# A change to a kernel

A Trainium2 kernel in Tile for eight cores. Each change is traced through the code before it is run; then its result is given, and at the end why.

## The inputs

From the reference program:

~~~python
D_MODEL = 1024
BATCH = 1
SEQ = 512
DEPTH = 2
CHUNK = 64
N_MIXERS = 4
Q_BLOCK = 128
EPS = 1e-6
SUBLN_EPS = 1e-5
NEG = -1e30
N_BUCKETS = 32
MAX_DISTANCE = 128
N_ATT_HEADS = 8
DA_HEADS = N_ATT_HEADS
DA_DIM = D_MODEL // (2 * DA_HEADS)
DA_VDIM = 2 * DA_DIM
CONV_WIDTH = 31
SA_HEADS = N_ATT_HEADS
SA_DIM = D_MODEL // SA_HEADS
SA_LATENT = 256
IDX_HEADS = 8
IDX_DIM = 64
TOPK_MAX = 256
SA_QBLOCK = 64
SA_IN = D_MODEL + SA_LATENT + IDX_HEADS * IDX_DIM + IDX_DIM + IDX_HEADS
SG_CHUNK = 128
SG_WIDTH = 2 * D_MODEL
SG_GROUPS = 8
FFN_DIM = 2816
FFN_CONV = 3
kernel_name = "hybrid_streaming_interleaved_trunk"
~~~

The reference program's inputs, by name, type and shape, before any split over the cores:

~~~text
x: bfloat16 [1, 512, 1024]
c: bfloat16 [1, 1024]
rel_table: bfloat16 [32, 8]
ada_w: bfloat16 [2, 1024, 6144]
ada_b: bfloat16 [2, 6144]
norm_g: bfloat16 [2, 2, 1024]
final_g: bfloat16 [1024]
da_w_in: bfloat16 [1, 1024, 3072]
da_lam: bfloat16 [1, 4, 64]
da_subln_g: bfloat16 [1, 128]
da_w_out: bfloat16 [1, 1024, 1024]
cv_w_pw1: bfloat16 [1, 1024, 2048]
cv_b_pw1: bfloat16 [1, 2048]
cv_w_dw: bfloat16 [1, 31, 1024]
cv_b_dw: bfloat16 [1, 1024]
cv_ln_g: bfloat16 [1, 1024]
cv_ln_b: bfloat16 [1, 1024]
cv_w_pw2: bfloat16 [1, 1024, 1024]
cv_b_pw2: bfloat16 [1, 1024]
sa_w_in: bfloat16 [0, 1024, 1864]
sa_kv_g: bfloat16 [0, 256]
sa_w_uk: bfloat16 [0, 256, 8, 128]
sa_w_uv: bfloat16 [0, 256, 8, 128]
sa_w_out: bfloat16 [0, 1024, 1024]
sg_w_in: bfloat16 [0, 1024, 4096]
sg_b_in: bfloat16 [0, 4096]
sg_ln_g: bfloat16 [0, 2048]
sg_ln_b: bfloat16 [0, 2048]
sg_w_s: bfloat16 [0, 8, 128, 128]
sg_b_s: bfloat16 [0, 8, 128]
sg_w_out: bfloat16 [0, 2048, 1024]
sg_b_out: bfloat16 [0, 1024]
ff_w_up: bfloat16 [2, 1024, 5632]
ff_w_dw: bfloat16 [2, 3, 5632]
ff_b_dw: bfloat16 [2, 5632]
ff_w_down: bfloat16 [2, 2816, 1024]
~~~

## The kernel

This version passes the check below. Parts that the changes do not touch are left out, as marked.

~~~python
import numpy as np
import concourse.bass as bass
from concourse import mybir
BF = mybir.dt.bfloat16
F32 = mybir.dt.float32
I32 = mybir.dt.int32
F16 = mybir.dt.float16
ACTF = mybir.ActivationFunctionType
OP = mybir.AluOpType
AX = mybir.AxisListType
GROUPS = [list(range(8))]
NEG = -1e30
LAM0 = 0.2
MW = (128, 128, 96)
def input_shard_spec():
    e = ("core_a", "core_b", "hbm")
    return {
        "rel_table": (None, e),
        "ff_w_down": (None, e, None),
        "cv_w_dw": (None, None, e),
        "cv_b_dw": (None, e),
    }
def _onehot():
    rel = np.arange(-511, 129)
    n = np.abs(rel)
    large = np.full_like(n, 8)
    for i, t in enumerate((12, 16, 23, 32, 46, 64, 91)):
        large = np.where(n >= t, 9 + i, large)
    b = np.where(n < 8, n, large) + np.where(rel > 0, 16, 0)
    oh = np.zeros((32, 640), np.float32)
    oh[b, np.arange(640)] = 1.0
    return oh
RS = 0.38420359
def kernel(tc, ins, outs):
# ... lines 35 to 39 left out
    fv_dram = nc.dram_tensor("fv_scratch", [1, 640], BF)
    eng = {mybir.EngineType.PE, mybir.EngineType.Activation, mybir.EngineType.DVE, mybir.EngineType.SP, mybir.EngineType.Pool}
    with tc.sbuf_pool(name="wp", bufs=1) as wp, tc.sbuf_pool(name="work", bufs=2) as sp, \
            tc.psum_pool(name="ps", bufs=5) as pp, tc.psum_pool(name="po", bufs=1) as pop, \
            tc.psum_pool(name="pb", bufs=2) as pbp, tc.manual_schedule(engines=eng):
        def load(dst, src):
            nc.sync.dma_start(out=dst, in_=src)
        def psum():
            return pp.tile([128, 512], F32, name="ps")
        def psumb(dt=BF):
            return pbp.tile([128, 1024], dt, name="pb")
        def bc(ap, n):
            return ap.unsqueeze(2).to_broadcast([ap.shape[0], ap.shape[1], n])
        def bck(ap):
            return ap.unsqueeze(1).to_broadcast([128, 8, ap.shape[1]])
        V_AB, V_NG, NV1 = 0, 12, 44
        abrow = wp.tile([12, 128], BF, name="abrow")
        ngrow = wp.tile([32, 128], BF, name="ngrow")
        crow = wp.tile([8, 128], BF, name="crow")
        load(crow[:], ins["c"][0].rearrange("(k p) -> k p", p=128))
        xt = wp.tile([128, 4, 1024], BF, name="xt")
        def load_x(i):
            load(xt[:, i], ins["x"][0, 128 * i:128 * i + 128])
        load_x(0)
        load_x(1)
        ada = [wp.tile([128, 8, 3, 256], BF, name=f"ada{l}") for l in range(2)]
        def load_ada(l, jj, k0):
            load(ada[l][:, k0:k0 + 4, jj, :],
                 ins["ada_w"][l, 128 * k0:128 * k0 + 512, bass.ds(pid * 256 + 2048 * jj, 256)]
                 .rearrange("(k p) c -> p k c", p=128))
# ... lines 70 to 74 left out
        tabc = wp.tile([32, 1], BF, name="tabc")
        oh = wp.tile([32, 640], BF, name="oh")
        win = wp.tile([128, 3, 8, 128], BF, name="win")
        def load_win(j, k0):
            load(win[:, j, k0:k0 + 4, :],
                 ins["da_w_in"][0, 128 * k0:128 * k0 + 512, bass.ds(pid * 128 + 1024 * j, 128)]
                 .rearrange("(k p) c -> p k c", p=128))
# ... lines 82 to 85 left out
        vrow2 = wp.tile([NV2, 128], BF, name="vrow2")
        sgrow = wp.tile([1, 128], BF, name="sgrow")
        lamr = wp.tile([128, 4, 64], BF, name="lamr")
        xo_row = wp.tile([64, 1024], BF, name="xo_row")
        drow = wp.tile([8, 2, 352], BF, name="drow")
        cwr = wp.tile([31, 128], BF, name="cwr")
        bm = wp.tile([128, 512], BF, name="bm")
        wout = wp.tile([128, 8, 1024], BF, name="wout")
        def load_bm():
            load(bm[:], bass.AP(fv_dram, 0, [[1, 128], [1, 512]]))
# ... lines 96 to 107 left out
            def one():
                if small:
                    load(*small.pop(0))
# ... lines 111 to 123 left out
        wup, wdn = [], []
        def ff_loads(l):
            up = wp.tile([128, 8, 2, 352], BF, name=f"wup{l}", tag=("wup0", "wout")[l])
            dn = wp.tile([128, 3, 1024], BF, name=f"wdn{l}", tag=("wdn0", "win")[l])
# ... lines 128 to 138 left out
        def pw2_loads():
            return [(pw2[0:1, r, 0:2], pw2[:, r], ins["cv_w_pw2"][0, 128 * r:128 * r + 128]) for r in range(8)]
        def batch(loads, n):
            nc.vector.memset(loads[0][0], 0.0)
            for _ in range(n):
                _, d, s_ = loads.pop(0)
                load(d, s_)
        pw1 = wp.tile([128, 8, 2, 128], BF, name="pw1")
        pw2 = wp.tile([128, 8, 1024], BF, name="pw2")
        def load_rest1():
            nc.vector.memset(ada[1][0:1, 0, 0, 0:2], 0.0)
            for jj in range(3):
                for k0 in (0, 4):
                    load_ada(1, jj, k0)
        def load_pw1():
            nc.vector.memset(pw1[0:1, 0, 0, 0:2], 0.0)
            for g in range(2):
                load(pw1[:, :, g], ins["cv_w_pw1"][0, :, bass.ds(pid * 128 + 1024 * g, 128)].rearrange("(k p) c -> p k c", p=128))
        warm = wp.tile([128, 256], BF, name="warm")
        nc.vector.memset(warm[:], 0.0)
        ident = wp.tile([128, 128], BF, name="ident")
        nc.gpsimd.memset(ident[:], 0.0)
        nc.gpsimd.affine_select(out=ident[:], in_=ident[:], compare_op=OP.not_equal, fill=1.0, base=0,
                                pattern=[[-1, 128]], channel_multiplier=1)
        identf = wp.tile([128, 128], F32, name="identf")
        nc.vector.tensor_copy(identf[:], ident[:])
        identh = wp.tile([128, 128], F16, name="identh")
        nc.vector.tensor_copy(identh[:], ident[:])
        nc.gpsimd.dma_start(out=tabc[:], in_=ins["rel_table"][:, :])
        nc.gpsimd.dma_start(out=oh[:], in_=oh_dram[:, :])
        nc.gpsimd.dma_start(out=ngrow[:], in_=ins["norm_g"][:, :, :].rearrange("l n (k p) -> (l n k) p", p=128))
        nc.gpsimd.dma_start(out=lamr[:], in_=ins["da_lam"][0].partition_broadcast(128))
        nc.gpsimd.dma_start(out=sgrow[:], in_=ins["da_subln_g"][:, :])
        anti = wp.tile([128, 128], BF, name="anti")
        nc.gpsimd.memset(anti[:], 0.0)
        nc.gpsimd.affine_select(out=anti[:], in_=anti[:], compare_op=OP.not_equal, fill=1.0, base=-127,
                                pattern=[[1, 128]], channel_multiplier=1)
        ones = wp.tile([128, 128], BF, name="ones")
# ... lines 177 to 179 left out
        epsr = wp.tile([128, 32], BF, name="epsr")
# ... lines 181 to 183 left out
        mhalf = wp.tile([128, 2], F32, name="mhalf")
        nc.vector.memset(mhalf[:], -0.5)
        def rpow(ms):
            r = sp.tile([128, 2], F32, name="rpow")
            nc.gpsimd.tensor_tensor(out=r[:], in0=ms, in1=mhalf[:], op=OP.pow)
            return r
        def warm_pe(n):
            if n == 0:
                return
            ps = psum()
            for _ in range(n):
                nc.tensor.matmul(ps[:, 0:256], warm[:, 0:128], warm[:], start=True, stop=True)
        warm_pe(7)
        pv = psumb()
        nc.tensor.transpose(pv[:, 0:8], crow[:], ident[:8, :8])
        cT = wp.tile([128, 8], F32, name="cT")
        nc.vector.tensor_copy(cT[:], pv[:, 0:8])
        cth = wp.tile([128, 8], F32, name="cth")
        nc.scalar.activation(cth[:], cT[:], ACTF.Tanh, scale=0.5)
        nc.vector.scalar_tensor_tensor(out=cth[:], in0=cth[:], scalar=1.0, in1=cT[:], op0=OP.add, op1=OP.mult)
        cact = wp.tile([128, 8], F16, name="cact")
        nc.vector.tensor_scalar(out=cact[:], in0=cth[:], scalar1=0.5, scalar2=None, op0=OP.mult)
        warm_pe(10)
        vT = wp.tile([128, NV1], F32, name="vT")
        def ab_cols():
            pv = psumb()
            nc.tensor.transpose(pv[:, 0:12], abrow[:], ident[:12, :12])
            nc.vector.tensor_copy(vT[:, 0:12], pv[:, 0:12])
        def ng_cols():
            pv = psumb()
            nc.tensor.transpose(pv[:, 0:32], ngrow[:], ident[:32, :32])
            nc.vector.tensor_scalar(out=vT[:, V_NG:NV1], in0=pv[:, 0:32], scalar1=RS, scalar2=None, op0=OP.mult)
        mods = {}
        def allgather(mine, every, pat, stream):
            with tc.collective(replica_groups=GROUPS, shared_outs=[every], sems=1, stream=stream) as cc:
                (r,) = cc.sems
                inc = cc.remote_dma_broadcast_einops(every, mine, remote_sem=r, repeat=pat)
                cc.wait_inc(r, inc, acquire=[every])
        cur = []
        def send_in(cc, sems, mine, every, **pat):
            incs = [cc.remote_dma_broadcast_einops(e, m, remote_sem=r, **pat) for r, m, e in zip(sems, mine, every)]
            for r, i, e in zip(sems, incs, every):
                cc.wait_inc(r, i, acquire=[e])
        class shared:
            def __init__(self, outs, n, stream):
                self.cm = tc.collective(replica_groups=GROUPS, shared_outs=outs, sems=n, stream=stream)
            def __enter__(self):
                cc = self.cm.__enter__()
                cur.append((cc, list(cc.sems)))
            def __exit__(self, *a):
                cur.pop()
                return self.cm.__exit__(*a)
        def allgather2(mine, every, pat, stream):
            n = len(mine)
            if cur:
                cc, sems = cur[-1]
                send_in(cc, [sems.pop(0) for _ in range(n)], mine, every, repeat=pat)
                return
            with tc.collective(replica_groups=GROUPS, shared_outs=every, sems=n, stream=stream) as cc:
                send_in(cc, cc.sems, mine, every, repeat=pat)
        def alltoall(mine, every, pat, stream):
            if cur:
                cc, sems = cur[-1]
                send_in(cc, [sems.pop(0)], [mine], [every], rearrange=pat)
                return
            with tc.collective(replica_groups=GROUPS, shared_outs=[every], sems=1, stream=stream) as cc:
                (r,) = cc.sems
                inc = cc.remote_dma_broadcast_einops(every, mine, remote_sem=r, rearrange=pat)
                cc.wait_inc(r, inc, acquire=[every])
        def ada_part(l, jjs, tag):
            n = len(jjs)
            ps = psum()
            for i, jj in enumerate(jjs):
                for a in range(2):
                    c0 = 2 * i + a
                    for k in range(8):
                        nc.tensor.matmul(ps[:, c0:c0 + 1], ada[l][:, k, jj, 128 * a:128 * a + 128], cact[:, k:k + 1],
                                         start=(k == 0), stop=(k == 7))
            return lambda: ada_send(l, jjs, tag, ps)
        def ada_send(l, jjs, tag, ps):
            n = len(jjs)
            mine = wp.tile([128, n, 2], F32, name=f"am{tag}")
            bias = vT[:, V_AB:V_AB + 12].rearrange("p (a x) -> p x a", a=2)[:, 3 * l + jjs[0]:3 * l + jjs[0] + n]
            nc.vector.tensor_tensor(out=mine[:], in0=ps[:, 0:2 * n].rearrange("p (j c) -> p j c", c=2), in1=bias, op=OP.add)
            ev = wp.tile([128, n, 16], F32, name=f"ae{tag}")
            allgather(mine[:], ev[:].rearrange("p j (r c) -> p j r c", c=2), "R p j c -> S p j R c", "ada")
            for i, jj in enumerate(jjs):
                mods[(l, 2 * jj)] = ev[:, i, 0:8]
                mods[(l, 2 * jj + 1)] = ev[:, i, 8:16]
        def gain(l, which):
            sc = mods[(l, 1 if which == 0 else 4)]
            a = wp.tile([128, 8], F32, name=f"gain{l}{which}")
            o = V_NG + (l * 2 + which) * 8
            nc.vector.scalar_tensor_tensor(out=a[:], in0=sc, scalar=1.0, in1=vT[:, o:o + 8], op0=OP.add, op1=OP.mult)
            return a[:]
        def rsq_steps(ms, n):
            y0 = sp.tile([128, n], F32, name=f"rs_y{n}")
            t = sp.tile([128, n], F32, name=f"rs_t{n}")
            v = sp.tile([128, n], F32, name=f"rs_v{n}")
            stt = nc.vector.scalar_tensor_tensor
            tt = nc.vector.tensor_tensor
            return v, [
                lambda: nc.vector.tensor_scalar(out=y0[:].bitcast(I32), in0=ms.bitcast(I32), scalar1=-0.5, scalar2=1597403007.0,
                                                op0=OP.mult, op1=OP.add),
                lambda: tt(out=t[:], in0=y0[:], in1=y0[:], op=OP.mult),
                lambda: tt(out=t[:], in0=t[:], in1=ms, op=OP.mult),
                lambda: stt(out=v[:], in0=t[:], scalar=-3.30390914, in1=t[:], op0=OP.add, op1=OP.mult),
                lambda: stt(out=v[:], in0=v[:], scalar=4.90667284, in1=y0[:], op0=OP.add, op1=OP.mult),
            ]
        def run(steps, fill=None):
            for st in steps:
                st()
                if fill:
                    fill.pop(0)()
            while fill:
                fill.pop(0)()
        def rsq(ms, n, fill=None):
            v, steps = rsq_steps(ms, n)
            run(steps[:1])
            run(steps[1:], fill)
            return v
        xo = [wp.tile([128, 8, 32], F32, name=f"xo{h}") for h in range(2)]
        def new_ht(nm):
            t = [wp.tile([128, 8, 258], F16, name=f"ht{nm}{h}", tag=f"ht{h}", bufs=2) for h in range(2)]
            nc.gpsimd.memset(t[0][:, :, 0:2], 0.0)
            return t
        xsq = {}
        def x_sq_a(h):
            ssq = wp.tile([128, 2], F32, name=f"xssq{h}")
            xsq[h] = ssq
            scr = sp.tile([128, 1024], BF, name="xscr", bufs=2)
            nc.scalar.activation(scr[:], xt[:, 2 * h], ACTF.Square, accum_out=ssq[:, 0:1])
            scr2 = sp.tile([128, 1024], BF, name="xscr", bufs=2)
            nc.vector.scalar_tensor_tensor(out=scr2[:], in0=xt[:, 2 * h + 1], scalar=1.0, in1=xt[:, 2 * h + 1],
                                           op0=OP.mult, op1=OP.mult, accum_out=ssq[:, 1:2])
        def x_sq_p():
            ssq = wp.tile([128, 2], F32, name="xssq1")
            xsq[1] = ssq
            scr = sp.tile([128, 1024], BF, name="xscr", bufs=2)
            nc.scalar.activation(scr[:], xt[:, 2], ACTF.Square, accum_out=ssq[:, 0:1])
        def x_sq_d():
            scr2 = sp.tile([128, 1024], BF, name="xscr", bufs=2)
            nc.vector.scalar_tensor_tensor(out=scr2[:], in0=xt[:, 3], scalar=1.0, in1=xt[:, 3],
                                           op0=OP.mult, op1=OP.mult, accum_out=xsq[1][:, 1:2])
        def x_sq_b(h, fill=()):
            ms = wp.tile([128, 2], F32, name=f"xms{h}")
            nc.vector.tensor_scalar(out=ms[:], in0=xsq[h][:], scalar1=1.0 / 1024, scalar2=1e-6, op0=OP.mult, op1=OP.add)
            r = rpow(ms[:])
            for f in fill:
                f()
            dgr = wp.tile([128, 2, 128], F16, name=f"dgr{h}")
            for i in range(2):
                nc.vector.tensor_scalar(out=dgr[:, i], in0=identh[:], scalar1=r[:, i:i + 1], scalar2=1.0 / RS,
                                        op0=OP.mult, op1=OP.mult)
            return dgr
        def x_tr(h, dgr):
            pss = []
            for kk in range(4):
                ps = psum()
                for k in range(2):
                    for i in range(2):
                        nc.tensor.matmul(ps[:, 256 * k + 128 * i:256 * k + 128 * i + 128],
                                         xt[:, 2 * h + i, 128 * (2 * kk + k):128 * (2 * kk + k) + 128], dgr[:, i],
                                         start=True, stop=True)
                pss.append(ps)
            return pss
        def x_ev(h, pss, ht, a1, s1, Ks=(0, 1, 2, 3, 4, 5, 6, 7)):
            for K in Ks:
                src = pss[K // 2][:, 256 * (K % 2):256 * (K % 2) + 256]
                dst = ht[h][:, K, 2:258]
                if K // 2 % 2 == 0:
                    nc.vector.tensor_scalar(out=dst, in0=src, scalar1=a1[:, K:K + 1], scalar2=s1[:, K:K + 1], op0=OP.mult, op1=OP.add)
                else:
                    nc.scalar.activation(dst, src, ACTF.Identity, bias=s1[:, K:K + 1], scale=a1[:, K:K + 1])
        qT = wp.tile([128, 512], F16, name="qT")
        kT = wp.tile([128, 512], F16, name="kT")
        vv = wp.tile([128, 4, 128], BF, name="vv")
        def qkv(h, ht, parts="qkv"):
            ht, o = ht[h], 2
            if "q" in parts:
                pq = psum()
                for k in range(8):
                    nc.tensor.matmul(pq[:, 0:256], win[:, 0, k], ht[:, k, o:o + 256], start=(k == 0), stop=(k == 7))
                nc.vector.tensor_scalar(out=qT[:, 256 * h:256 * h + 256], in0=pq[:, 0:256], scalar1=0.125, scalar2=None, op0=OP.mult)
            if "k" in parts:
                pk = psum()
                for k in range(8):
                    nc.tensor.matmul(pk[:, 0:256], win[:, 1, k], ht[:, k, o:o + 256], start=(k == 0), stop=(k == 7))
                nc.scalar.copy(kT[:, 256 * h:256 * h + 256], pk[:, 0:256])
            if "v" in parts:
                pvv = psum()
                for i in range(2):
                    for k in range(8):
# ... lines 377 to 379 left out
        oT = [wp.tile([128, 256], BF, name=f"oT{h}") for h in range(2)]
        oR = [wp.tile([128, 8, 32], BF, name=f"oR{h}") for h in range(2)]
        att = {}
        opsum = {}
        def lg(i):
            w = 128 * (i + 1)
            ps = [psum()[:, 0:w], psum()[:, 0:w]]
            for m in range(2):
                nc.tensor.matmul(ps[m], anti[:], bm[:, 384 - 128 * i:512], start=True, stop=False)
                nc.tensor.matmul(ps[m], qT[64 * m:64 * m + 64, 128 * i:128 * i + 128], kT[64 * m:64 * m + 64, 0:w],
                                 start=False, stop=True)
            sm = sp.tile([128, 2], F32, name="sm")
            nm = sp.tile([128, 2], F32, name="nm")
            es = []
            for m in range(2):
                nc.vector.tensor_reduce(out=nm[:, m:m + 1], in_=ps[m], axis=AX.X, op=OP.max, negate=True)
                e = sp.tile([128, 512], F16, name=f"e{m}")
                nc.scalar.activation(e[:, 0:w], ps[m], ACTF.Exp, bias=nm[:, m:m + 1], accum_out=sm[:, m:m + 1])
                es.append(e)
            att[i] = (es, sm)
        def sm2_parts(i):
# ... lines 401 to 403 left out
            def a():
                rs = sp.tile([128, 2], F32, name="rs")
                st["rs"] = rs
                nc.vector.reciprocal(rs[:], sm[:])
            def b():
                rs = st["rs"]
                nc.vector.tensor_tensor(out=rs[:, 1:2], in0=rs[:, 1:2], in1=nlam[:], op=OP.mult)
                p1 = sp.tile([128, 512], F16, name="p1")
                st["p1"] = p1
                nc.vector.tensor_scalar(out=p1[:, 0:w], in0=es[0][:, 0:w], scalar1=rs[:, 0:1], scalar2=None, op0=OP.mult)
            def c():
                p = sp.tile([128, 512], F16, name="p")
                nc.vector.scalar_tensor_tensor(out=p[:, 0:w], in0=es[1][:, 0:w], scalar=st["rs"][:, 1:2], in1=st["p1"][:, 0:w],
                                               op0=OP.mult, op1=OP.add)
                att[i] = p
            return [a, b, c]
        def sm2(i):
            for f in sm2_parts(i):
                f()
        def tp(i, wn=0):
            h, ii = i // 2, i % 2
            w = 128 * (i + 1)
            p = att[i]
            if ii == 0:
                opsum[h] = (pop.tile([128, 512], F32, name="po"), sp.tile([128, 2], F32, name="ossq"))
            ops, ossq = opsum[h]
            pb = psumb(F16)
            for kb in range(i + 1):
                nc.tensor.transpose(pb[:, 128 * kb:128 * kb + 128], p[:, 128 * kb:128 * kb + 128], identh[:])
            pT = sp.tile([128, 512], F16, name="pT")
            nc.scalar.copy(pT[:, 0:w], pb[:, 0:w])
            warm_pe(wn)
            for kb in range(i + 1):
                nc.tensor.matmul(ops[:, 128 * ii:128 * ii + 128], pT[:, 128 * kb:128 * kb + 128], vv[:, kb],
                                 start=(kb == 0), stop=(kb == i))
            scr = sp.tile([128, 128], BF, name="oscr")
            nc.scalar.activation(scr[:], ops[:, 128 * ii:128 * ii + 128], ACTF.Square, accum_out=ossq[:, ii:ii + 1])
        def subln(h, fill=None):
            ops, ossq = opsum[h]
            ms = sp.tile([128, 2], F32, name="oms")
            nc.vector.tensor_scalar(out=ms[:], in0=ossq[:], scalar1=1.0 / 128, scalar2=1e-5, op0=OP.mult, op1=OP.add)
            r = rpow(ms[:])
            for f in fill or ():
                f()
            on = sp.tile([128, 2, 128], F16, name="on")
            for ii in range(2):
                nc.vector.tensor_scalar(out=on[:, ii], in0=ops[:, 128 * ii:128 * ii + 128], scalar1=r[:, ii:ii + 1],
                                        scalar2=1.0 / RS, op0=OP.mult, op1=OP.mult)
            att["on"] = on
        def o_send(h):
            on = att["on"]
            pb = psumb(F16)
            for ii in range(2):
                nc.tensor.transpose(pb[:, 128 * ii:128 * ii + 128], on[:, ii], identh[:])
            nc.vector.tensor_scalar(out=oT[h][:], in0=pb[:, 0:256], scalar1=sg8[:, 0:1], scalar2=None, op0=OP.mult)
            alltoall(oT[h][:].rearrange("p (s j) -> p s j", s=8), oR[h][:], "R p S j -> S p R j", f"s{h}")
        def proj_tok(w, rhs, g, h):
            proj_ev(proj_mm(w, rhs), g, h)
        def proj_mm(w, rhs):
            ps = psum()
            for m in range(8):
                for r in range(8):
                    nc.tensor.matmul(ps[:, 32 * m:32 * m + 32], w[:, r, 128 * m:128 * m + 128], rhs[:, r],
                                     start=(r == 0), stop=(r == 7))
            return ps
        def proj_ev(ps, g, h):
            t = sp.tile([128, 8, 32], F32, name="rt")
            nc.vector.tensor_tensor(out=t[:], in0=ps[:, 0:256].rearrange("p (m j) -> p m j", m=8), in1=bc(g, 32), op=OP.mult)
            nc.vector.tensor_tensor(out=xo[h][:], in0=xo[h][:], in1=t[:], op=OP.add)
        nst = {}
        def norm_a(h, a):
            xa = sp.tile([128, 8, 32], F32, name="xa")
            nc.gpsimd.tensor_tensor(out=xa[:], in0=xo[h][:], in1=bc(a, 32), op=OP.mult)
            sq = sp.tile([128, 8, 32], BF, name="sq")
            nc.scalar.activation(sq[:], xo[h][:], ACTF.Square)
            nst[h] = (xa, sq)
        def norm_steps(h, s, dt=F16):
            xa, sq = nst[h]
            ps = psum()
            nc.tensor.matmul(ps[:, 0:32], ones[:], epsr[:], start=True, stop=False)
            for k in range(8):
                nc.tensor.matmul(ps[:, 0:32], ones[:], sq[:, k], start=False, stop=(k == 7))
            r, steps = rsq_steps(ps[:, 0:32], 32)
            dst = sp.tile([128, 8, 32], dt, name="hm")
            if s is None:
                steps.append(lambda: nc.vector.tensor_tensor(out=dst[:], in0=xa[:], in1=bck(r[:]), op=OP.mult))
            else:
                steps.append(lambda: nc.vector.tensor_tensor(out=xa[:], in0=xa[:], in1=bck(r[:]), op=OP.mult))
                steps.append(lambda: nc.vector.tensor_tensor(out=dst[:], in0=xa[:], in1=bc(s, 32), op=OP.add))
            return dst, steps
        def norm_b(h, s, name, dt=F16, fill=None):
            dst, steps = norm_steps(h, s, dt)
            run(steps[:1])
            run(steps[1:], fill)
            return dst
        def gather(h, s, ht, name, fill=None):
            run(gather_steps(h, s, ht, name), fill)
        def ht_halves(ht, h):
            return [ht[h][:, k:k + 4, 2:258].rearrange("p k (r j) -> p k r j", r=8) for k in (0, 4)]
        def gather_steps(h, s, ht, name):
            hm, steps = norm_steps(h, None if name == "B" else s)
            def send():
                if h == 1 and name != "B":
                    nc.gpsimd.tensor_copy(ht[1][:, :, 0:2], ht[0][:, :, 256:258])
                allgather2([hm[:, k:k + 4] for k in (0, 4)], ht_halves(ht, h),
                           "R p k j -> S p k R j", f"s{h}")
            return steps + [send]
        dT = wp.tile([128, 6, 8], F32, name="dT")
        cvs = {}
        def up(h, l, ht, q, defer=False, late=False):
            m, g = q // 2, q % 2
            mw = MW[m]
            if q == 0:
                cvs[("hid", h)] = wp.tile([128, 3, 256], BF, name=f"hid{h}")
            ps = psum()
            for k in range(8):
                nc.tensor.matmul(ps[:mw, 0:258], wup[l][:, k, g, 128 * m:128 * m + mw], ht[h][:, k, :],
                                 start=(k == 0), stop=(k == 7))
            t = sp.tile([128, 256], F32, name=f"cvt{g}")
            def fa():
                nc.scalar.activation(t[:mw], ps[:mw, 2:258], ACTF.Identity, bias=dT[:mw, q, 6 + l:7 + l],
                                     scale=dT[:mw, q, 3 * l + 2:3 * l + 3])
            if not late:
                fa()
            def f1():
                nc.vector.scalar_tensor_tensor(out=t[:mw], in0=ps[:mw, 1:257], scalar=dT[:mw, q, 3 * l + 1:3 * l + 2],
                                               in1=t[:mw], op0=OP.mult, op1=OP.add)
            def f2():
                o = sp.tile([128, 256], BF, name=f"cvo{g}")
                nc.vector.scalar_tensor_tensor(out=o[:mw], in0=ps[:mw, 0:256], scalar=dT[:mw, q, 3 * l:3 * l + 1],
                                               in1=t[:mw], op0=OP.mult, op1=OP.add)
                cvs[(h, q)] = o
            if late:
                return [fa, f1, f2]
            if defer:
                return [f1, f2]
            f1()
            f2()
        def silu(h, m):
            mw = MW[m]
            sg = sp.tile([128, 256], BF, name="sg")
            nc.scalar.activation(sg[:mw], cvs[(h, 2 * m)][:mw], ACTF.Silu)
            cvs[("sg", h, m)] = sg
        def hmul(h, m, pool=False):
            mw = MW[m]
            (nc.gpsimd if pool else nc.vector).tensor_tensor(out=cvs[("hid", h)][:mw, m], in0=cvs[("sg", h, m)][:mw], in1=cvs[(h, 2 * m + 1)][:mw], op=OP.mult)
        def down(h, l, g, part):
            hid = cvs[("hid", h)]
            if part == 0:
                cvs[("dn", h)] = ([psum() for _ in range(4)] if h and l else
                                  [pbp.tile([128, 512], F32, name="pb"), pbp.tile([128, 512], F32, name="pb"),
                                   pop.tile([128, 512], F32, name="po"), psum()])
                for m in range(8):
                    for kt in range(2):
                        nc.tensor.matmul(cvs[("dn", h)][m // 2][:, 256 * (m % 2):256 * (m % 2) + 256],
                                         wdn[l][:MW[kt], kt, 128 * m:128 * m + 128], hid[:MW[kt], kt],
                                         start=(kt == 0 and m % 2 == 0), stop=False)
                return
            pds = [wp.tile([128, 4, 256], BF, name=f"pd{h}{i}") for i in range(2)]
# ... lines 563 to 569 left out
        def new_rv(l, h):
            rvs = [wp.tile([128, 8, 128], BF, name=f"rv{l}{h}{i}", tag=f"rv{h}{i}") for i in range(2)]
            cvs[("rv", h)] = rvs
            return [r[:] for r in rvs]
        def down_ev(cc, sems, h, l, g, pds, rvs):
            hid = cvs[("hid", h)]
            for m in range(8):
                ps = cvs[("dn", h)][m // 2][:, 256 * (m % 2):256 * (m % 2) + 256]
                if m % 2 == 0:
                    for b in range(2):
                        nc.tensor.matmul(cvs[("dn", h)][m // 2][:, 256 * b:256 * b + 256],
                                         wdn[l][:MW[2], 2, 128 * (m + b):128 * (m + b) + 128],
                                         hid[:MW[2], 2], start=False, stop=(b == 1))
                dst = pds[m // 4][:, m % 4, :]
                if m // 2 % 2 == 0:
                    nc.vector.tensor_scalar(out=dst, in0=ps, scalar1=g[:, m:m + 1], scalar2=None, op0=OP.mult)
                else:
                    nc.scalar.activation(dst, ps, ACTF.Copy, scale=g[:, m:m + 1])
                if m % 4 == 3:
                    i = m // 4
                    send_in(cc, [sems.pop(0)], [pds[i][:].rearrange("p m (s j) -> p m s j", s=8)],
                            [rvs[i][:].rearrange("p r (m j) -> p r m j", m=4)], rearrange="R p m S j -> S p R m j")
        def sum_rv(h, a):
            rvs = cvs[("rv", h)]
            ps = psum()
            for i in range(2):
                for r in range(8):
                    nc.tensor.matmul(ps[:, 128 * i:128 * i + 128], ident[:], rvs[i][:, r], start=(r == 0), stop=(r == 7))
            nc.vector.tensor_tensor(out=xo[h][:], in0=ps[:, 0:256].rearrange("p (m j) -> p m j", m=8), in1=xo[h][:], op=OP.add)
            if a is not None:
                norm_a(h, a)
        def ups(h, l, ht, ms, flush=True):
            for m in ms:
                up(h, l, ht, 2 * m)
                if ("pend", h) in cvs:
                    hmul(h, cvs.pop(("pend", h)))
                up(h, l, ht, 2 * m + 1)
                silu(h, m)
                cvs[("pend", h)] = m
            if flush:
                hmul(h, cvs.pop(("pend", h)))
        gb = wp.tile([128, 542], BF, name="gb")
        cR = [wp.tile([128, 8, 32], BF, name=f"cR{h}") for h in range(2)]
        def conf_up(h, ht, mid=None):
            ht, o = ht[h], 2
            pa, pg = psum(), psum()
            for k in range(8):
                nc.tensor.matmul(pg[:, 0:256], pw1[:, k, 1], ht[:, k, o:o + 256], start=(k == 0), stop=(k == 7))
            if mid:
                mid[0]()
            t = sp.tile([128, 256], F32, name="glt", tag="cvt0")
            nc.scalar.activation(t[:], pg[:, 0:256], ACTF.Tanh, bias=cbias[:, 1:2], scale=0.5)
            for k in range(8):
                if k == 4 and mid:
                    mid[1]()
                nc.tensor.matmul(pa[:, 0:256], pw1[:, k, 0], ht[:, k, o:o + 256], start=(k == 0), stop=(k == 7))
            return [
                lambda: nc.vector.tensor_scalar(out=t[:], in0=t[:], scalar1=1.0, scalar2=None, op0=OP.add),
                lambda: nc.vector.scalar_tensor_tensor(out=gb[:, 30 + 256 * h:286 + 256 * h], in0=pa[:, 0:256],
                                                       scalar=cbias[:, 0:1], in1=t[:], op0=OP.add, op1=OP.mult),
            ]
        def conv(h, t0, t1, defer=False):
            if t0 == 0:
                cvs[("pc", h)] = pop.tile([128, 512], F32, name="po")
            pc = cvs[("pc", h)]
            for tap in range(t0, t1):
                nc.tensor.matmul(pc[:, 0:256], dg[:, tap], gb[:, 256 * h + tap:256 * h + tap + 256], start=(tap == 0), stop=(tap == 30))
            if t1 < 31:
                return
            cb = wp.tile([128, 256], BF, name=f"cb{h}")
            def tail():
                nc.vector.tensor_scalar(out=cb[:], in0=pc[:, 0:256], scalar1=vT2[:, V_BD:V_BD + 1], scalar2=None, op0=OP.add)
                conv_send(h, cb)
            if defer:
                return tail
            tail()
        def conv_send(h, cb):
            alltoall(cb[:].rearrange("p (s j) -> p s j", s=8), cR[h][:], "R p S j -> S p R j", f"s{h}")
        def add_pbg(h):
            nc.vector.tensor_tensor(out=xo[h][:], in0=xo[h][:], in1=bc(pbg[:], 32), op=OP.add)
        def ln_mm(h):
            sq = sp.tile([128, 8, 32], BF, name="sq")
            ps, ps2 = psum(), psum()
            xc = sp.tile([128, 8, 32], F32, name="xc")
            m2 = sp.tile([128, 32], F32, name="mu")
            xg = sp.tile([128, 8, 32], F32, name="xa")
            va = sp.tile([128, 32], F32, name="va")
            cvs[("ln", h)] = (xg, va)
            def mean():
                nc.scalar.activation(sq[:], cR[h][:], ACTF.Square)
                for k in range(8):
                    nc.tensor.matmul(ps[:, 0:32], ones[:], cR[h][:, k], start=(k == 0), stop=(k == 7))
                nc.scalar.activation(m2[:], ps[:, 0:32], ACTF.Square)
                nc.vector.tensor_tensor(out=xc[:], in0=cR[h][:], in1=bck(ps[:, 0:32]), op=OP.subtract)
                nc.gpsimd.tensor_tensor(out=xg[:], in0=xc[:], in1=bc(vT2[:, V_LG:V_LG + 8], 32), op=OP.mult)
            def var():
                for k in range(8):
                    nc.tensor.matmul(ps2[:, 0:32], ones[:], sq[:, k], start=(k == 0), stop=(k == 7))
            return mean, var, ps2, m2
        def ln_va(h, ps2, m2):
            va = cvs[("ln", h)][1]
            nc.vector.scalar_tensor_tensor(out=va[:], in0=ps2[:, 0:32], scalar=1e-6, in1=m2[:], op0=OP.add, op1=OP.subtract)
            nc.vector.tensor_scalar(out=va[:], in0=va[:], scalar1=1e-6, scalar2=None, op0=OP.max)
        def ln(h, fill=None):
            xg, va = cvs[("ln", h)]
            r, steps = rsq_steps(va[:], 32)
            steps.append(lambda: nc.vector.tensor_tensor(out=xg[:], in0=xg[:], in1=bck(r[:]), op=OP.mult))
            run(steps, fill)
            nc.vector.tensor_tensor(out=xg[:], in0=xg[:], in1=bc(vT2[:, V_LB:V_LB + 8], 32), op=OP.add)
            si = sp.tile([128, 8, 32], BF, name="si")
            nc.scalar.activation(si[:], xg[:], ACTF.Silu)
            cvs[("si", h)] = si
        def finish_steps(h):
            hf, steps = norm_steps(h, None, BF)
            cvs[("hf", h)] = hf
            return steps
        def finish_b(h):
            hf = cvs[("hf", h)]
            pb = psumb()
            for k in range(8):
                nc.tensor.transpose(pb[:32, 128 * k:128 * k + 128], hf[:, k], ident[:])
            fos = [wp.tile([32, 512], BF, name=f"fo{h}{i}") for i in range(2)]
            nc.vector.tensor_copy(fos[0][:], pb[:32, 0:512])
            nc.scalar.copy(fos[1][:], pb[:32, 512:1024])
            finish_c(h, fos)
        def new_fr(h, n):
            w = 1024 // n
            cvs[("fr", h)] = [wp.tile([32, 8, w], BF, name=f"fr{h}{i}", tag=(("pw2", "pw1"), ("ada0", "ada1", "oh", "bm"))[h][i])
                              for i in range(n)]
            return cvs[("fr", h)]
        def finish_c(h, fos):
            n = len(fos)
            w = 1024 // n
            frs = cvs.get(("fr", h)) or new_fr(h, n)
            allgather2([f[:] for f in fos], [f[:] for f in frs], "R p f -> S p R f", f"s{h}")
            for i in range(n):
                q = (nc.sync, nc.scalar)[i % 2 if h else 0]
                q.dma_start(out=out[0, 256 * h:256 * h + 256, w * i:w * i + w].rearrange("(r j) c -> j r c", r=8),
                            in_=frs[i][:])
        def finish_last():
            rvs = cvs[("rv", 1)]
            sq = [sp.tile([128, 4, 32], BF, name=f"fsq{i}") for i in range(2)]
            xg = [sp.tile([128, 4, 32], F32, name=f"fxg{i}") for i in range(2)]
            pt = []
            sums = []
            for i in range(2):
                ps = psum()
                for r in range(8):
                    nc.tensor.matmul(ps[:, 0:128], ident[:], rvs[i][:, r], start=(r == 0), stop=(r == 7))
                sums.append(ps)
                x = xo[1][:, 4 * i:4 * i + 4]
                nc.vector.tensor_tensor(out=x, in0=ps[:, 0:128].rearrange("p (m j) -> p m j", m=4), in1=x, op=OP.add)
                nc.vector.tensor_tensor(out=xg[i][:], in0=x, in1=bc(fg[:, 4 * i:4 * i + 4], 32), op=OP.mult)
                nc.scalar.activation(sq[i][:], x, ACTF.Square)
            po = pop.tile([128, 512], F32, name="po")
            for q in range(2):
                pt.append(psum())
                for k in (2 * q, 2 * q + 1):
                    nc.tensor.transpose(pt[q][:32, 128 * (k % 2):128 * (k % 2) + 128], xg[0][:, k], identf[:])
            for k in range(8):
                nc.tensor.matmul(po[:32, 0:1], sq[k // 4][:, k % 4], ones[:, 0:1], start=(k == 0), stop=(k == 7))
            for q in range(2, 4):
                pt.append(psum())
                for k in (2 * q, 2 * q + 1):
                    nc.tensor.transpose(pt[q][:32, 128 * (k % 2):128 * (k % 2) + 128], xg[1][:, k - 4], identf[:])
            ms = sp.tile([32, 1], F32, name="fms")
            nc.vector.tensor_scalar(out=ms[:], in0=po[:32, 0:1], scalar1=1e-6, scalar2=None, op0=OP.add)
            r = sp.tile([32, 1], F32, name="fr_r")
            nc.gpsimd.tensor_tensor(out=r[:], in0=ms[:], in1=mhalf[:32, 0:1], op=OP.pow)
            rr = sp.tile([32, 1], F32, name="fr_s")
            nc.vector.tensor_scalar(out=rr[:], in0=r[:], scalar1=1.0 / RS, scalar2=None, op0=OP.mult)
            fos = [wp.tile([32, 256], BF, name=f"fo1{i}") for i in range(4)]
            for q in range(4):
                if q % 2 == 0:
                    nc.vector.tensor_scalar(out=fos[q][:], in0=pt[q][:32, 0:256], scalar1=rr[:, 0:1], scalar2=None, op0=OP.mult)
                else:
                    nc.scalar.activation(fos[q][:], pt[q][:32, 0:256], ACTF.Copy, scale=rr[:, 0:1])
            finish_c(1, fos)
        ht0 = new_ht("0")
        fps, fps2 = psum(), pop.tile([128, 512], F32, name="po")
        nc.tensor.matmul(fps[0:1, 0:320], tabc[:], oh[:, 0:320], start=True, stop=True)
        nc.tensor.matmul(fps2[0:1, 0:320], tabc[:], oh[:, 320:640], start=True, stop=True)
        warm_pe(6)
        x_sq_a(0)
        fvr = wp.tile([1, 640], BF, name="fvr")
# ... lines 755 to 758 left out
        dgr0 = x_sq_b(0, [ab_cols, send, ng_cols])
        warm_pe(5)
        pss = x_tr(0, dgr0)
        nc.vector.memset(win[0:1, 1, 4, 0:2], 0.0)
# ... lines 763 to 768 left out
        load_rest0()
        warm_pe(5)
        lp = wp.tile([128, 2, 64], F32, name="lp")
        nc.vector.tensor_tensor(out=lp[:], in0=lamr[:, 0:4:2, :], in1=lamr[:, 1:4:2, :], op=OP.mult)
        ls = wp.tile([128, 2], F32, name="ls")
        nc.vector.tensor_reduce(out=ls[:], in_=lp[:], axis=AX.X, op=OP.add)
        le = wp.tile([128, 2], F32, name="le")
        nc.scalar.activation(le[:], ls[:], ACTF.Exp)
        a1 = gain(0, 0)
        s1 = mods[(0, 0)]
        x_ev(0, pss, ht0, a1, s1)
        qkv(0, ht0, "qk")
        nlam = wp.tile([128, 1], F32, name="nlam")
        nc.vector.scalar_tensor_tensor(out=nlam[:], in0=le[:, 1:2], scalar=-LAM0, in1=le[:, 0:1], op0=OP.add, op1=OP.subtract)
        psg = psumb()
        nc.tensor.transpose(psg[:, 0:1], sgrow[:], ident[:1, :1])
        sg8 = wp.tile([128, 1], F32, name="sg8")
# ... lines 786 to 794 left out
        dgr1 = x_sq_b(1, sm2_parts(1))
        warm_pe(6)
        pss = x_tr(1, dgr1)
        x_ev(1, pss, ht0, a1, s1, (0, 1, 2, 3))
        tp(1)
        x_ev(1, pss, ht0, a1, s1, (4, 5, 6, 7))
        subln(0)
        pb = psumb()
        for k in range(8):
            nc.tensor.transpose(pb[:, 64 * k:64 * k + 64], xo_row[:, 128 * k:128 * k + 128], ident[:64, :64])
        for h in range(2):
            nc.scalar.copy(xo[h][:], pb[:, 0:512].rearrange("p (k a j) -> p a k j", k=8, a=2)[:, h])
        qkv(1, ht0, "qkv")
        o_send(0)
        l_ff0 = ff_loads(0)
        batch(l_ff0, 8)
        lg(2)
        send = ada_part(0, [1, 2], "01")
        send()
        lg(3)
        g1 = mods[(0, 2)]
        a2 = gain(0, 1)
        pp0 = proj_mm(wout, oR[0])
        pv2 = psumb()
        nc.tensor.transpose(pv2[:, 0:NV2], vrow2[:], ident[:NV2, :NV2])
        nc.tensor.transpose(pv2[:, 64:95], cwr[:], ident[:31, :31])
        for m in range(3):
            for g in range(2):
                o = 128 + 8 * (2 * m + g)
                nc.tensor.transpose(pv2[:MW[m], o:o + 8], drow[:, g, 128 * m:128 * m + MW[m]], ident[:8, :8])
        sm2(2)
        proj_ev(pp0, g1, 0)
        norm_a(0, a2)
        tp(2, 5)
        sm2(3)
        htA = new_ht("A")
        steps = gather_steps(0, mods[(0, 3)], htA, "A")
        cw = wp.tile([128, 31], BF, name="cw")
        nc.scalar.activation(cw[:], pv2[:, 64:95], ACTF.Copy, scale=0.5)
        dg = wp.tile([128, 31, 128], BF, name="dg", tag="xt")
        def dg_build(t0, t1):
            nc.gpsimd.tensor_tensor(out=dg[:, t0:t1], in0=ident[:].unsqueeze(1).to_broadcast([128, t1 - t0, 128]),
                                    in1=bc(cw[:, t0:t1], 128), op=OP.mult)
        run(steps)
        tp(3, 4)
        tsil = sp.tile([128, 2], F32, name="tsil")
        nc.scalar.activation(tsil[:], warm[:, 0:2], ACTF.Silu)
        vT2 = wp.tile([128, NV2], F32, name="vT2")
        nc.scalar.activation(vT2[:, 0:16], pv2[:, 0:16], ACTF.Copy, scale=RS)
        nc.scalar.copy(vT2[:, 16:NV2], pv2[:, 16:NV2])
        nc.scalar.copy(dT[:, 0:4], pv2[:, 128:160].rearrange("p (a b) -> p a b", b=8))
        nc.scalar.copy(dT[:96, 4:6], pv2[:96, 160:176].rearrange("p (a b) -> p a b", b=8))
        subln(1)
        warm_pe(9)
        o_send(1)
        f = up(0, 0, htA, 0, defer=True)
        for t0 in range(0, 16, 4):
            dg_build(t0, t0 + 4)
        batch(l_ff0, 3)
        load_rest1()
        f[0]()
        f[1]()
        proj_tok(wout, oR[1], g1, 1)
        norm_a(1, a2)
        f = up(0, 0, htA, 1, defer=True)
        f[0]()
        f[1]()
        silu(0, 0)
        f = up(0, 0, htA, 2, defer=True)
        steps = gather_steps(1, mods[(0, 3)], htA, "A")
        f3 = up(0, 0, htA, 3, defer=True)
        run(steps, [lambda: hmul(0, 0, True)] + f + f3)
        load_pw1()
        silu(0, 1)
        up(0, 0, htA, 4)
        hmul(0, 1, True)
        up(0, 0, htA, 5)
        silu(0, 2)
        hmul(0, 2)
        send = ada_part(1, [0, 1, 2], "1")
        send()
        g2a = mods[(0, 5)]
        nc.vector.memset(gb[:, 0:30], 0.0)
        new_rv(0, 0)
        down(0, 0, g2a, 0)
        down(0, 0, g2a, 1)
        for t0 in range(16, 31, 4):
            dg_build(t0, min(31, t0 + 4))
        ups(1, 0, htA, [0], flush=False)
        l_pw2, l_ff1 = pw2_loads(), ff_loads(1)
        batch(l_pw2, 6)
        b1 = gain(1, 0)
        b2 = gain(1, 1)
        g1b = mods[(1, 2)]
        pbg = wp.tile([128, 8], F32, name="pbg")
        nc.vector.tensor_tensor(out=pbg[:], in0=g1b, in1=vT2[:, V_PB2:V_PB2 + 8], op=OP.mult)
        htB = new_ht("B")
        s1h = wp.tile([128, 8], F16, name="s1h")
        nc.vector.tensor_copy(s1h[:], mods[(1, 0)])
        cbias = wp.tile([128, 2], F32, name="cbias")
        def conf_bias():
            ps = psum()
            for g in range(2):
                for k in range(8):
                    nc.tensor.matmul(ps[:, g:g + 1], pw1[:, k, g], s1h[:, k:k + 1], start=(k == 0), stop=(k == 7))
            nc.vector.tensor_tensor(out=cbias[:], in0=ps[:, 0:2], in1=vT2[:, V_B1:V_B1 + 2], op=OP.add)
            nc.vector.tensor_scalar(out=cbias[:, 1:2], in0=cbias[:, 1:2], scalar1=0.5, scalar2=None, op0=OP.mult)
        def ffn_tail(l, ht, a, g, mk, after2):
# ... lines 903 to 908 left out
            f4 = up(1, l, ht, 4, defer=True)
            steps = mk()
            f3[0]()
            f3[1]()
            f5 = up(1, l, ht, 5, defer=True)
            def f4b():
                f4[1]()
                silu(1, 2)
            def f5b():
                f5[1]()
                hmul(1, 2)
            run(steps, [f4[0], f4b, lambda: hmul(1, 1), f5[0], f5b])
            down(1, l, g, 0)
            down(1, l, g, 1)
            after2()
        with shared(ht_halves(htB, 0) + new_rv(0, 1), 4, "s1"):
            ffn_tail(0, htA, b1, g2a, lambda: gather_steps(0, mods[(1, 0)], htB, "B"), lambda: add_pbg(0))
        conf_bias()
        run(conf_up(0, htB))
        batch(l_pw2, 2)
        batch(l_ff1, 3)
        with shared(ht_halves(htB, 1) + [cR[0][:]], 3, "s1"):
            sum_rv(1, b1)
            conv(0, 0, 6)
            gather(1, mods[(1, 0)], htB, "B")
            add_pbg(1)
            conv(0, 6, 31)
        warm_pe(2)
        *mv, ps2, m2 = ln_mm(0)
        f = conf_up(1, htB, mid=mv)
        f[0]()
        ln_va(0, ps2, m2)
        ln(0, f[1:])
        batch(l_ff1, 5)
        conv(1, 0, 8)
        pp0 = proj_mm(pw2, cvs[("si", 0)])
        proj_ev(pp0, g1b, 0)
        norm_a(0, b2)
        conv(1, 8, 20)
        htC = new_ht("C")
        with shared(ht_halves(htC, 0) + [cR[1][:]], 3, "s0"):
            steps = gather_steps(0, mods[(1, 3)], htC, "C")
            ct = conv(1, 20, 31, defer=True)
            run(steps, [lambda: None] * 4 + [ct])
        batch(l_ff1, 3)
        warm_pe(8)
        mean, var, ps2, m2 = ln_mm(1)
        mean()
        var()
        ln_va(1, ps2, m2)
        ln(1)
        warm_pe(4)
        f0 = up(0, 1, htC, 0, defer=True)
        f1 = up(0, 1, htC, 1, defer=True)
        pp1 = proj_mm(pw2, cvs[("si", 1)])
        f0[0]()
        f0[1]()
        f2 = up(0, 1, htC, 2, late=True)
        proj_ev(pp1, g1b, 1)
        silu(0, 0)
        norm_a(1, b2)
        f2.pop(0)()
        steps = gather_steps(1, mods[(1, 3)], htC, "C")
        run(steps, [f1[0], f1[1], lambda: hmul(0, 0, True)])
        f2[0]()
        f2[1]()
        up(0, 1, htC, 3)
        silu(0, 1)
        cvs[("pend", 0)] = 1
        up(0, 1, htC, 4)
        hmul(0, cvs.pop(("pend", 0)), True)
        up(0, 1, htC, 5)
        silu(0, 2)
        fB = up(1, 1, htC, 0, defer=True)
        hmul(0, 2)
        fg = vT2[:, V_FG:V_FG + 8]
        g2b = mods[(1, 5)]
        new_rv(1, 0)
        down(0, 1, g2b, 0)
        fB[0]()
        fB[1]()
        down(0, 1, g2b, 1)
        up(1, 1, htC, 1)
        silu(1, 0)
        cvs[("pend", 1)] = 0
        with shared(new_rv(1, 1) + [f[:] for f in new_fr(0, 2) + new_fr(1, 4)], 8, "s1"):
            ffn_tail(1, htC, fg, g2b, lambda: finish_steps(0), lambda: finish_b(0))
            warm_pe(10)
            finish_last()
~~~

## The check

Each version is built for the chip and then run in the instruction-level simulator with its race detector on. The run must end, and the outputs must be finite and agree with the reference within bounds. A version can fail by a data race, a semaphore race, a deadlock, NaN or inf, wrong values, a read of memory that it has not written, or a refusal by the build. The simulator fills memory that was never written with NaN and refuses most reads of bytes that still belong to an earlier tile. Tile gives a tile its slot at its first write; tiles of one tag take their slots in the order in which the code first writes them, while other ready work may be reordered; a deadlock over slots is found when the kernel is built.

## Change 1, to the kernel above

~~~diff
--- before.py
+++ after.py
@@ -303,9 +303,12 @@
             run(steps[1:], fill)
             return v
         xo = [wp.tile([128, 8, 32], F32, name=f"xo{h}") for h in range(2)]
-        def new_ht(nm):
+        def new_ht(nm, s=None):
             t = [wp.tile([128, 8, 258], F16, name=f"ht{nm}{h}", tag=f"ht{h}", bufs=2) for h in range(2)]
-            nc.gpsimd.memset(t[0][:, :, 0:2], 0.0)
+            if s is None:
+                nc.gpsimd.memset(t[0][:, :, 0:2], 0.0)
+            else:
+                nc.gpsimd.tensor_scalar(out=t[0][:, :, 0:2], in0=bc(s, 2), scalar1=-1.0, scalar2=None, op0=OP.mult)
             return t
         xsq = {}
         def x_sq_a(h):
@@ -501,7 +504,7 @@
         def ht_halves(ht, h):
             return [ht[h][:, k:k + 4, 2:258].rearrange("p k (r j) -> p k r j", r=8) for k in (0, 4)]
         def gather_steps(h, s, ht, name):
-            hm, steps = norm_steps(h, None if name == "B" else s)
+            hm, steps = norm_steps(h, None)
             def send():
                 if h == 1 and name != "B":
                     nc.gpsimd.tensor_copy(ht[1][:, :, 0:2], ht[0][:, :, 256:258])
@@ -509,7 +512,26 @@
                            "R p k j -> S p k R j", f"s{h}")
             return steps + [send]
         dT = wp.tile([128, 6, 8], F32, name="dT")
+        nc.gpsimd.memset(dT[:], 0.0)
+        fb = wp.tile([128, 2, 6], F32, name="fb")
         cvs = {}
+        def ffn_bias(l, s):
+            sh = sp.tile([128, 8], F16, name="sh")
+            nc.vector.tensor_copy(sh[:], s)
+            cs = sp.tile([128, 6], F32, name="cs")
+            nc.vector.tensor_tensor(out=cs[:], in0=dT[:, :, 3 * l], in1=dT[:, :, 3 * l + 1], op=OP.add)
+            nc.vector.tensor_tensor(out=cs[:], in0=cs[:], in1=dT[:, :, 3 * l + 2], op=OP.add)
+            ps = psum()
+            for q in range(6):
+                m, g = q // 2, q % 2
+                for k in range(8):
+                    nc.tensor.matmul(ps[:MW[m], q:q + 1], wup[l][:, k, g, 128 * m:128 * m + MW[m]], sh[:, k:k + 1],
+                                     start=(k == 0), stop=(k == 7))
+            def ev():
+                for p, a, b in ((128, 0, 4), (MW[2], 4, 6)):
+                    nc.vector.tensor_tensor(out=cs[:p, a:b], in0=ps[:p, a:b], in1=cs[:p, a:b], op=OP.mult)
+                    nc.vector.tensor_tensor(out=fb[:p, l, a:b], in0=cs[:p, a:b], in1=dT[:p, a:b, 6 + l], op=OP.add)
+            return ev
         def up(h, l, ht, q, defer=False, late=False):
             m, g = q // 2, q % 2
             mw = MW[m]
@@ -521,7 +543,7 @@
                                  start=(k == 0), stop=(k == 7))
             t = sp.tile([128, 256], F32, name=f"cvt{g}")
             def fa():
-                nc.scalar.activation(t[:mw], ps[:mw, 2:258], ACTF.Identity, bias=dT[:mw, q, 6 + l:7 + l],
+                nc.scalar.activation(t[:mw], ps[:mw, 2:258], ACTF.Identity, bias=fb[:mw, l, q:q + 1],
                                      scale=dT[:mw, q, 3 * l + 2:3 * l + 3])
             if not late:
                 fa()
@@ -827,7 +849,7 @@
         norm_a(0, a2)
         tp(2, 5)
         sm2(3)
-        htA = new_ht("A")
+        htA = new_ht("A", mods[(0, 3)])
         steps = gather_steps(0, mods[(0, 3)], htA, "A")
         cw = wp.tile([128, 31], BF, name="cw")
         nc.scalar.activation(cw[:], pv2[:, 64:95], ACTF.Copy, scale=0.5)
@@ -845,8 +867,9 @@
         nc.scalar.copy(dT[:, 0:4], pv2[:, 128:160].rearrange("p (a b) -> p a b", b=8))
         nc.scalar.copy(dT[:96, 4:6], pv2[:96, 160:176].rearrange("p (a b) -> p a b", b=8))
         subln(1)
-        warm_pe(9)
+        fbe = ffn_bias(0, mods[(0, 3)])
         o_send(1)
+        fbe()
         f = up(0, 0, htA, 0, defer=True)
         for t0 in range(0, 16, 4):
             dg_build(t0, t0 + 4)
@@ -945,13 +968,13 @@
         proj_ev(pp0, g1b, 0)
         norm_a(0, b2)
         conv(1, 8, 20)
-        htC = new_ht("C")
+        htC = new_ht("C", mods[(1, 3)])
         with shared(ht_halves(htC, 0) + [cR[1][:]], 3, "s0"):
             steps = gather_steps(0, mods[(1, 3)], htC, "C")
             ct = conv(1, 20, 31, defer=True)
             run(steps, [lambda: None] * 4 + [ct])
         batch(l_ff1, 3)
-        warm_pe(8)
+        ffn_bias(1, mods[(1, 3)])()
         mean, var, ps2, m2 = ln_mm(1)
         mean()
         var()
~~~

### Trace

**1. The diff, hunk by hunk.**
- `new_ht(nm, s=None)`: with `s`, the pad `t[0][:, :, 0:2]` (F16, tag `ht0`, bufs=2) is written by a GpSimd `tensor_scalar` from `bc(s, 2)` times -1 instead of a memset.
- `gather_steps`: `norm_steps(h, None)` always, so A and C send `hm` without the shift.
- `dT` gets a GpSimd memset; new `fb` [128,2,6] F32 in `wp`; new `ffn_bias` with work tiles `sh` and `cs` and one `ps` bank.
- `up`: the bias of `fa` becomes `fb[:mw, l, q:q + 1]`.
- `htA` and `htC` are created with `mods[(0, 3)]` and `mods[(1, 3)]`.
- `warm_pe(9)` becomes `ffn_bias(0, ...)`, with `fbe()` after `o_send(1)`; `warm_pe(8)` becomes `ffn_bias(1, ...)()`.

**2. Algebra.** Before, h = h' + s with h' = `xa`·r, and the two columns left of token 0 held h = 0. `up` forms w0·P[t] + w1·P[t+1] + w2·P[t+2] + b, with P = Wᵀh over columns 0..257. Removing s takes (w0+w1+w2)·Wᵀs out of every output, which belongs in the bias. The pad must then be h' = -s.
- Is the tap sum right? `cs` adds `dT[:, :, 3 * l]`, `+1` and `+2`, the same three indices as `f2`, `f1` and `fa`. For l=1 these are 3, 4, 5; the biases are 6 and 7.
- At t=0 the pad columns give -Wᵀs twice and the bias returns (w0+w1+w2)·Wᵀs. The net shift is w2·Wᵀs, as before. Pad and `sh` are both F16 roundings of s, so the cancellation is as good as fp32.
- For h=1 the pad is copied from `ht[0][:, :, 256:258]`, which holds h', so it stays consistent.
- B passed None already. `conf_bias` supplies its shift, and `conf_up` reads from column `o = 2`, so the zero pad of B is unaffected.

**3. Pad write.** Does `s` exist with that shape? `ada_part(0, [1, 2], "01")` and its `send()` precede `htA`; `mods[(0, 3)]` is `ev[:, 0, 8:16]`, [128,8] F32. `bc(s, 2)` is [128,8,2], and the output is [128,8,2]. Both operands are in SBUF, which GpSimd may access. `mods[(1, 3)]` comes from `ada_part(1, [0, 1, 2], "1")`, well before `htC`. The pad columns 0:2 are disjoint from the gathered 2:258. The first writer of `ht0`'s slot is still a GpSimd instruction at the same place, so the tag order stands.

**4. Step count.** A and C gathers had 5 rsq steps + 2 + send = 8, now 7. Do the fills still fit?
- `run(steps, [lambda: hmul(0, 0, True)] + f + f3)`: 5 fills after steps 1 to 5, then the multiply and the send.
- In the `shared` block with `htC`, `ct` runs after step 5 and the send is step 7. `ct` still pops one semaphore first, then the send pops two, 3 of 3. Neither the pairing nor the order of the sends has changed.
- `[f1[0], f1[1], lambda: hmul(0, 0, True)]` uses three steps. `run` tests `if fill`, so none is popped from an empty list.

**5. `dT` coverage.** `cs` reads all 128 partitions of all six rows. `nc.scalar.copy(dT[:96, 4:6], ...)` leaves partitions 96..127 of rows 4 and 5 alone. Would NaN be read there? `nc.gpsimd.memset(dT[:], 0.0)` writes them before, and Tile orders the ScalarE overwrite and the VectorE reads. In program order both dT copies stand ahead of `subln(1)` and `ffn_bias(0, ...)`.

**6. Bias matmuls.** q runs 0..5; q=0 is m=0, g=0, width 128, column 0; q=3 is m=1, g=1, column 3; q=5 is m=2, g=1, width 96, column 5. Each runs 8 k with its own start and stop, one group after another. A start clears the bits of the bank, not its data, as the Trainium skill's PSUM page states. Earlier closed columns therefore keep their sums.
- `ev` reads columns 0:4 over 128 partitions and 4:6 over 96: exactly what was written.
- The stationary is bf16 and the moving F16, the pair `up` uses with `ht`.
- Each `ev` multiply has one PSUM input and one SBUF input, which respects VectorE's limit of one tensor input from PSUM; the add has two SBUF inputs, both starting at partition 0.
- `fb[:128, l, 0:4]` and `fb[:96, l, 4:6]` cover every `fb[:mw, l, q:q + 1]` that `up` reads.

**7. Weights present?** `ffn_bias` reads all k, both g and all 352 columns of `wup[l]`. For l=0, `batch(l_ff0, 8)` is earlier and `batch(l_ff0, 3)` later. Could an up-weight piece be among the last three? The inside of `ff_loads` is left out. What is printed: `up(0, 0, htA, 0)` stood ahead of that last batch and reads all k of g=0. The total is 11, and `dn` has three kt blocks, which fits 8 pieces of `up` followed by 3 of `dn`. No printed line shows an up piece in the later batch. For l=1 the batches 3+5+3 are all issued before `ffn_bias(1, ...)`, so any order serves there.

**8. Order of `fb`.** `fbe()` stands ahead of the first `up(0, 0, ...)`, whose `fa` runs at once on ScalarE. `ffn_bias(1, ...)()` stands ahead of `up(0, 1, htC, 0)`. The l=0 ups of h=1, in `ups(1, 0, ...)` and `ffn_tail(0, ...)`, read the l=0 slice, which the l=1 write does not touch.

**9. Deadlock.** VectorE order is: `subln(1)` writes, `sh`, `cs`, the `oT` evacuation of `o_send(1)`, then `ev`. TensorE order is: bias matmuls (needing `sh` and the `wup` loads), the `o_send` transposes, then `up`. The `oT` evacuation waits on transposes that wait on `sh`, which is earlier on VectorE, so there is no cycle. The `wup0` loads precede and do not need `o_send(1)`.
- The `ps` bank is held across `o_send(1)`, which allocates only from `pb`. `warm_pe(9)` took one `ps` slot as well, so the tag has as many tiles as before; `up` takes a free one of the five.
- For l=1, `ev` runs at once, before `ln_mm(1)` takes two banks.

**10. Space and removed warmers.** Growth is `fb` at 48 bytes plus `sh` and `cs` at two slots each, well under 1 KiB after padding. The removed `warm_pe` calls had no reader, so no reader's wait goes with them.

**11. Weighing.** Algebra, padding, coverage and order all close. The riskiest new access is the read of the whole of `wup[0]` before `batch(l_ff0, 3)`; it closes on `batch(l_ff0, 8)` preceding it, as far as the printed lines show, with `ff_loads` itself unseen. Next is the full-height `dT` read, closed by the memset. The forecast is a pass.

Verdict before the run: it passes the check (chance of passing: 87 in 100).

### Result

The version passed the check.

## Why change 1 passed

A near version read memory that it had not written, or went out of bounds:

~~~text
concourse.bass_interp.WorkerFailure: Worker process crashed during simulation: 1 (exit code 1), 2 (exit code 1), 3 (exit code 1), 6 (exit code 1), 7 (exit code 1), 8 (exit code 1)
Worker 1 raised RuntimeError: Attempt to read data for sbuf tensor dT_209 (id: 46) accessed memory that's partially uninitialized
(The other workers' errors are in this exception's `raised`, and on stderr.)
~~~

From that version to this one:

~~~diff
--- before.py
+++ after.py
@@ -513,4 +513,5 @@
             return steps + [send]
         dT = wp.tile([128, 6, 8], F32, name="dT")
+        nc.gpsimd.memset(dT[:], 0.0)
         fb = wp.tile([128, 2, 6], F32, name="fb")
         cvs = {}
~~~

The change makes `ffn_bias` read `dT` at full height: `cs[:]` is formed from `dT[:, :, 3 * l]`, `3 * l + 1` and `3 * l + 2`, all 128 partitions of all six rows. The printed copies into rows 4 and 5 are narrower. `nc.scalar.copy(dT[:96, 4:6], ...)` fills only 96 partitions of rows 4 and 5, since `MW` is `(128, 128, 96)`. Partitions 96 to 127 of those two rows have no other printed writer.

`nc.gpsimd.memset(dT[:], 0.0)` writes them first. The near version differs by that one line, and its message names the tensor: "sbuf tensor dT_209" and "partially uninitialized". The message does not name the reading instruction; likely it is the first `tensor_tensor` into `cs`. The deciding rule is the check's own: a version can fail by a read of memory that it has not written.

Before the change, every printed read of `dT` in `up` was cut to `[:mw]`, which kept it inside the written part. The values summed on the extra partitions are never used: `ev` handles rows 4 and 5 only up to `MW[2]`.

The rest holds because the removed shift returns through `fb`, which adds the tap sum times the shift's own up-projection to the bias, and the pad holds -s so that the two columns before token 0 still act as zero.

On a chip. No chip run of this version is shown, and a pass in the simulator leaves that open.

The trace in hindsight. The forecast was right. Step 5 decided it: it asked whether partitions 96..127 of rows 4 and 5 would be unwritten and closed on the memset, which is the line the near version lacks. Step 11 ranked that read second, behind the `wup[0]` loads. Step 7 rested on the left-out body of `ff_loads`, inferring 8 up pieces followed by 3 of `dn`; the pass shows that no unwritten weight bytes were read there, though it does not show the split. The pass also settles for the simulator the step counts of step 4 and the order argued in steps 8 and 9.

To carry over. When a change reads a whole tile that earlier code only read in row-limited slices, compare the written partitions of each row with the new read, and look for an initial write that covers the remainder.
